# A change to a kernel

A Trainium2 kernel in raw Bass. Each change is traced through the code before it is run; then its result is given, and at the end why.

## The inputs

From the reference program:

~~~python
D_MODEL = 1024
BATCH = 1
SEQ = 1024
DEPTH = 2
DEC_BATCH = 1
DEC_SEQ = 64
PAST_LEN = 2048
CHUNK = 64
N_EVEN = (DEPTH + 1) // 2
N_ODD = DEPTH // 2
HEAD_DIM = 64
Q_BLOCK = 128
LN_EPS = 1e-5
ALPHA = (2 * DEPTH) ** 0.25
BETA = (8 * DEPTH) ** -0.25
D_FF = 4 * D_MODEL
A_HEADS = 8
A_KV_HEADS = 2
A_GROUP = A_HEADS // A_KV_HEADS
WINDOW = 128
WIN_CHUNKS = WINDOW // CHUNK
B_HEADS = 8
B_WIDTH = B_HEADS * HEAD_DIM
W_LORA = 64
A_LORA = 64
G_LORA = 128
B_COLS = 3 * B_WIDTH + W_LORA + A_LORA + G_LORA
RWKV_GN_EPS = 64e-5
C_HEADS = 4
C_VDIM = 2 * HEAD_DIM
C_WIDTH = C_HEADS * C_VDIM
D_HEADS = 8
D_KV_HEADS = 2
D_GROUP = D_HEADS // D_KV_HEADS
IDX_HEADS = 8
IDX_DIM = 64
TOPK_MAX = 256
EVEN_SPLIT = [A_HEADS * HEAD_DIM, A_KV_HEADS * HEAD_DIM, A_KV_HEADS * HEAD_DIM, B_COLS]
COLS_E = sum(EVEN_SPLIT)
COLS_O = sum(ODD_SPLIT)
D_MIX_E = A_HEADS * HEAD_DIM + B_WIDTH
D_MIX_O = C_WIDTH + D_HEADS * HEAD_DIM
kernel_name = 'chunk_streaming_hybrid_encoder_step'
~~~

The reference program's inputs, by name, type and shape:

~~~text
x_prompt: float32 [1, 1024, 1024]
x_sample: float32 [1, 64, 1024]
cache_a_k: float32 [1, 1, 128, 2, 64]
cache_a_v: float32 [1, 1, 128, 2, 64]
state_b_shift: float32 [1, 1, 1, 1792]
state_b_wkv: float32 [1, 1, 8, 64, 64]
cache_c_k: float32 [1, 1, 2048, 4, 2, 64]
cache_c_v: float32 [1, 1, 2048, 4, 128]
cache_d_k: float32 [1, 1, 2048, 2, 64]
cache_d_v: float32 [1, 1, 2048, 2, 64]
cache_d_kidx: float32 [1, 1, 2048, 64]
w_in_even: float32 [1, 1024, 2560]
sink_a: float32 [1, 8]
mu_b: float32 [1, 1792]
w0_b: float32 [1, 512]
w_up_b: float32 [1, 64, 512]
a0_b: float32 [1, 512]
a_up_b: float32 [1, 64, 512]
g_up_b: float32 [1, 128, 512]
k_k_b: float32 [1, 512]
k_a_b: float32 [1, 512]
r_k_b: float32 [1, 8, 64]
lnx_g_b: float32 [1, 512]
lnx_b_b: float32 [1, 512]
w_out_even: float32 [1, 1024, 1024]
w_in_odd: float32 [1, 1024, 2888]
lam_q1_c: float32 [1, 64]
lam_k1_c: float32 [1, 64]
lam_q2_c: float32 [1, 64]
lam_k2_c: float32 [1, 64]
subln_g_c: float32 [1, 128]
w_out_odd: float32 [1, 1024, 1024]
ln_mix_g: float32 [2, 1024]
ln_mix_b: float32 [2, 1024]
ln_ffn_g: float32 [2, 1024]
ln_ffn_b: float32 [2, 1024]
w_ff_up: float32 [2, 1024, 4096]
w_ff_down: float32 [2, 4096, 1024]
~~~

## The kernel

This version passes the check below. Parts that the changes do not touch are left out, as marked.

~~~python
import math
import numpy as np
# ... lines 3 to 12 stand in the diff
ACT = mybir.ActivationFunctionType
AX = mybir.AxisListType
D = 1024
KD = D // 128
TP = 1024
TS = 64
T = TP + TS
TB = T // 4
# ... lines 21 to 27 left out
FF = 4096
ALPHA = 4 ** 0.25
# ... lines 30 to 37 left out
ROWS = {}
# ... lines 39 to 41 left out
    ROWS[_n] = _at
# ... lines 43 to 53 left out
def constants():
# ... lines 55 to 69 left out
    for n in (1, 2, 4, 8, 16, 32):
        low = (p // (2 * n) == q // (2 * n)) & (p // n > q // n)
# ... lines 72 to 86 left out
class Steps:
    def __init__(self, nc, name, steps):
        self.sem, self.steps, self.at = nc.alloc_semaphore(name), list(steps), 0
    def step(self, name):
        assert self.steps[self.at % len(self.steps)] == name, (name, self.steps[self.at % len(self.steps)])
        self.at += 1
        return self.sem, 1
    def done(self, t, name):
        return t * len(self.steps) + self.steps.index(name) + 1
    def rounds(self, t):
        return t * len(self.steps)
def ds(start, n):
    return bass.ds(start, n) if not isinstance(start, int) else slice(start, start + n)
def repeat(engine, parts, body):
    for start, end in parts:
        if end - start == 1:
            body(start, start == 0)
        else:
            with engine.Fori(start, end) as i:
                body(i, False)
class Core:
    pass
def blocks4(ap):
    return ap.rearrange("p (b t) -> p b t", b=4)
def bank(m, b):
    return m.ps[:, b * 512:(b + 1) * 512]
def linear_out(m, buf):
# ... lines 114 to 168 stand in the diff
    return [(slot[:, 0:4], src[:, 0:4]), (slot[:, 4:8], src[:, 4:8])]
def grouped_columns(slot, w, base, a):
    return [(slot[:, :, 64 * g:64 * g + 64], w[:, :, base + 256 * g + 64 * a:base + 256 * g + 64 * a + 64])
# ... lines 172 to 194 stand in the diff
            if u == 1:
                return [(slot[:, :, 0:64], w[:, :, 2816:2880]), (slot[:, :, 64:128], w[:, :, 2816:2880])]
            if u == 3:
                return halves(slot[:, :, 0:8], w[:, :, 2880:2888])
            at = {0: 2048, 2: 2176}[u]
            return halves(slot, w[:, :, at:at + 128])
# ... lines 201 to 212 stand in the diff
def project_out(m, name, w, mixed, grouped):
# ... lines 214 to 255 stand in the diff
                for b in range(4):
                    at = 2048 + b * 512
                    last = nc.tensor.matmul(m.ps[:, at:at + TB], m.c("mean"), sq[:, k % 2, b * TB:(b + 1) * TB],
                                            start=(k == 0), stop=(k == 7), skip_group_check=True)
                last.then_inc(*P.step(f"v{k}"))
        @block.vector
# ... lines 262 to 269 stand in the diff
            for k in range(8):
                nc.vector.tensor_tensor(m.x[:, k, :], m.x[:, k, :], rstd, ALU.mult).then_inc(*V.step(f"n{k}"))
        @block.scalar
        def _(act):
            for k in range(8):
# ... lines 275 to 277 left out
                nc.scalar.activation(sq[:, k % 2], m.x[:, k, :], ACT.Square).then_inc(*A.step(f"s{k}"))
            act.wait_ge(P.sem, P.done(0, "v7"))
            nc.scalar.activation(blocks4(rstd), linear_out(m, 1), ACT.Sqrt,
                                 bias=m.eps(0)).then_inc(*A.step("std"))
            for k in range(8):
                act.wait_ge(V.sem, V.done(0, f"n{k}"))
                nc.scalar.activation(m.x[:, k, :], m.x[:, k, :], ACT.Identity, scale=m.col(gain + k),
                                     bias=m.col(shift + k)).then_inc(*A.step(f"g{k}"))
def start(m):
    nc, io = m.nc, m.io
# ... lines 288 to 292 left out
    sample = nc.alloc_semaphore("sample_loaded")
# ... lines 294 to 300 left out
    with nc.Block() as block:
        @block.sync
        def _(sp):
            sp.dma_start(m.const, io["consts"][:, 0:m.nconst]).then_inc(consts, 16)
            sp.dma_start(natural[:, 0:8, :], io["x_prompt"][0].rearrange("(t p) d -> p t d", p=128))\
              .then_inc(prompt, 16)
            sp.dma_start(natural[0:TS, 8, :], io["x_sample"][0]).then_inc(sample, 16)
        @block.scalar
        def _(act):
            act.wait_ge(cleared, 1)
            n = 0
            for name, src, count in by_rows:
                act.dma_start(rows[ROWS[name]:ROWS[name] + count, :],
                              src[0].rearrange("(k p) -> k p", p=128)).then_inc(params, 16)
# ... lines 315 to 319 left out
            for name, src in (("mixg", "ln_mix_g"), ("mixb", "ln_mix_b"), ("ffng", "ln_ffn_g"), ("ffnb", "ln_ffn_b")):
                act.dma_start(rows[ROWS[name]:ROWS[name] + 16, :],
                              io[src].rearrange("l (k p) -> (l k) p", p=128)).then_inc(params, 16)
# ... lines 323 to 357 left out
def window_attention(m):
    nc, io = m.nc, m.io
# ... lines 360 to 371 left out
    top, low, total, sink_e, inv = (st[:, 8 * n:8 * n + 8] for n in range(5))
# ... lines 373 to 377 left out
    with nc.Block() as block:
# ... lines 379 to 390 left out
            sp.dma_start(rows(io["a_k_p"]), out_rows[:, 0, :]).then_inc(stored, 16)
            sp.dma_start(rows(io["a_k_s"])[64:128], out_rows[0:64, 1, :]).then_inc(stored, 16)
            sp.wait_ge(stored, 16 * 6)
# ... lines 394 to 399 stand in the diff
                nc.tensor.transpose(bank(m, bk)[0:n, 0:128], src, m.c("ident")).then_inc(*pre.step(name))
            for t in range(9):
                n = 128 if t < 8 else TS
# ... lines 403 to 410 left out
        def _(dve):
            for t in range(9):
                n = 128 if t < 8 else TS
                dve.wait_ge(pre.sem, pre.done(0, f"v{t}"))
                nc.vector.tensor_copy(vn[0:n, t, :], bank(m, t % 4)[0:n, 0:128]).then_inc(*prev.step(f"v{t}"))
            for name, bk, dst in (("kc", 4, kct), ("k7", 5, out_rows[:, 0, :]), ("k8", 6, out_rows[0:64, 1, :])):
                dve.wait_ge(pre.sem, pre.done(0, name))
                n = dst.shape[0]
                nc.vector.tensor_copy(dst, bank(m, bk)[0:n, 0:128]).then_inc(*prev.step(name))
    P = Steps(nc, "a_pe", ["scores", "pt0", "pt1", "out", "turn"])
    V = Steps(nc, "a_dve", [f"logits{h}" for h in range(8)] + ["max", "top", "low", "pt1", "sum", "inv", "norm"])
# ... lines 422 to 424 left out
    with nc.Block() as block:
        def rounds(engine, body):
# ... lines 427 to 431 left out
        def _(act):
            def body(t, first, sample):
# ... lines 434 to 437 left out
                nc.scalar.activation(qz[0:64, 0:4, 0:n], qs[0:64], ACT.Copy, scale=SCALE).then_inc(*A.step("q0"))
# ... lines 439 to 441 left out
                act.wait_ge(V.sem, V.done(t, "low"))
# ... lines 443 to 449 left out
                if first:
                    nc.scalar.activation(pt[:, 0:4, 1, :], move[:, :, 1, :], ACT.Copy).then_inc(*A.step("pt0"))
# ... lines 452 to 455 left out
                else:
                    nc.scalar.activation(pt[:, 0:4], move, ACT.Copy).then_inc(*A.step("pt0"))
# ... lines 458 to 464 left out
        def _(dve):
            def body(t, first, sample):
                a, _, z = keys(first, sample)
                dve.wait_ge(P.sem, P.done(t, "scores"))
                for h in range(8):
                    at = h * 256
                    nc.vector.scalar_tensor_tensor(
                        out=logits[:, h, a * 128:z], in0=m.c("distA")[:, a * 128:z],
                        scalar=-2.0 ** (-(h + 1)), in1=m.ps[:, at + a * 128:at + z],
                        op0=ALU.mult, op1=ALU.add).then_inc(*V.step(f"logits{h}"))
# ... lines 475 to 480 left out
                nc.vector.tensor_scalar(low, inv, -1.0, None, ALU.mult).then_inc(*V.step("low"))
# ... lines 482 to 503 left out
        def _(pe):
# ... lines 505 to 512 left out
            def body(t, first, sample):
# ... lines 514 to 552 left out
def rwkv_prepare(m):
    nc, io = m.nc, m.io
# ... lines 555 to 567 left out
    sg, cum, before, tmp = (m.arena[:, w + n * T:w + n * T + T] for n in range(4))
# ... lines 569 to 572 left out
    loaded = nc.alloc_semaphore("b_weights_loaded")
# ... lines 574 to 578 left out
        def _(sp):
            sp.dma_start(wa_up[0:64], io["w_up_b"][0]).then_inc(loaded, 16)
            sp.dma_start(wa_up[64:128], io["a_up_b"][0]).then_inc(loaded, 16)
            sp.dma_start(m.g_up, io["g_up_b"][0]).then_inc(loaded, 16)
            sp.wait_ge(S.sem, S.done(0, "last"))
            for n, out in enumerate(("b_shift_p", "b_shift_s")):
                sp.dma_start(io[out][0, 0, 0].rearrange("(k p) -> k p", p=128), lastr[14 * n:14 * n + 14, :])                  .then_inc(stored, 16)
            sp.wait_ge(stored, 32)
# ... lines 587 to 593 left out
                last = nc.vector.tensor_tensor(edge[:, a:b, 1], m.cols[:, ROWS["shift"] + a:ROWS["shift"] + b],
                                               p[:, at:at + b - a, TP], ALU.subtract)
# ... lines 596 to 607 left out
            nc.vector.tensor_copy(lastr[0:28, :], bank(m, 0)[0:28, 0:128]).then_inc(*S.step("last"))
        @block.tensor
        def _(pe):
            pe.wait_ge(S.sem, S.done(0, "edge"))
            nc.tensor.transpose(bank(m, 0)[0:28, 0:128], lastc, m.c("ident")).then_inc(S2, 1)
# ... lines 613 to 616 left out
    V = Steps(nc, "b_dve", ["kk", "kk2", "cum", "before", "ak", "k", "rk", "rkk", "rnorm", "kkn", "bon", "b",
                            "A", "K", "B", "pc"])
# ... lines 619 to 668 left out
            dve.wait_ge(S.sem, S.done(0, "last"))
# ... lines 670 to 706 left out
def rwkv_chunks(m):
    nc, io = m.nc, m.io
    w = m.chunk_at
    slot = {}
    for name in ("R", "A", "B", "K", "V", "Vn", "Bn", "Kn", "X0", "XT0", "XT1", "LT", "LkT", "MbT", "MkT", "T1"):
        slot[name] = m.arena[:, w:w + 512]
# ... lines 713 to 718 left out
    src = {"R": p[:, 4:8, :], "A": m.kk, "B": m.a, "K": p[:, 8:12, :], "V": p[:, 12:16, :]}
    LEVELS = (2, 4, 8, 16, 32)
    pairs = (("L", "A", "B"), ("LT", "B", "A"), ("LkT", "K", "A"), ("MbT", "B", "R"), ("MkT", "K", "R"))
# ... lines 722 to 725 left out
    V = Steps(nc, "w_dve", ["copyR", "copyA", "L", "X1", "LT", "XT1m", "XT1", "LkT", "MbT", "MkT"]
              + sum([[f"T{n}"] + ([f"X{n}"] if n < 32 else []) + [f"XT{n}"] for n in LEVELS], [])
              + ["U", "SA", "Sadd", "S"])
# ... lines 729 to 738 left out
        def _(pool):
            for n in ("R", "A", "B", "K", "V", "S"):
                last = nc.gpsimd.memset(slot[n], 0.0)
            last.then_inc(cleared, 1)
# ... lines 743 to 846 left out
    with nc.Block() as block:
# ... lines 848 to 862 left out
        def _(act):
            def between(engine):
                act.wait_ge(st_turn, 2)
                act.wait_ge(stored, 32 * 4)
            over_chunks(act, chunk_scalar, between)
# ... lines 868 to 890 left out
        def _(sp):
            sp.wait_ge(V.sem, V.rounds(NCHUNK))
            sp.wait_ge(P.sem, P.rounds(NCHUNK))
# ... lines 894 to 904 left out
def rwkv_finish(m):
# ... lines 906 to 909 left out
    V = Steps(nc, "e_dve", ["mean", "centred", "rstd", "normal", "bonus", "gated"])
    A = Steps(nc, "e_act", ["square", "std", "affine"])
    y = m.y
    with nc.Block() as block:
# ... lines 914 to 919 left out
        def _(pe):
            for h in range(4):
                if h:
                    pe.wait_ge(V.sem, V.done(h - 1, "gated"))
                sums(0, m.c("heads"), y[:, h], "mean")
                sums(2048, m.g_up[:, h * 128:h * 128 + 128], m.p[:, 19, :], "gate")
                pe.wait_ge(A.sem, A.done(h, "square"))
                sums(0, m.c("heads"), sq, "var")
        @block.vector
        def _(dve):
            for h in range(4):
# ... lines 931 to 936 left out
                nc.vector.tensor_tensor(y[:, h], y[:, h], tmp, ALU.subtract).then_inc(*V.step("centred"))
# ... lines 938 to 942 left out
                nc.vector.tensor_tensor(y[:, h], y[:, h], m.p[:, m.bonus[h], :], ALU.add).then_inc(*V.step("bonus"))
# ... lines 944 to 948 left out
        def _(act):
            for h in range(4):
                act.wait_ge(V.sem, V.done(h, "centred"))
                nc.scalar.activation(sq, y[:, h], ACT.Square).then_inc(*A.step("square"))
                act.wait_ge(P.sem, P.done(h, "var"))
                nc.scalar.activation(blocks4(tmp), linear_out(m, 0), ACT.Sqrt, bias=m.eps(2), scale=1.0 / HD)\
                    .then_inc(*A.step("std"))
                act.wait_ge(V.sem, V.done(h, "normal"))
                nc.scalar.activation(y[:, h], y[:, h], ACT.Identity, scale=m.col(ROWS["lnxg"] + h),
                                     bias=m.col(ROWS["lnxb"] + h)).then_inc(*A.step("affine"))
def turn_rows(m):
    nc, io = m.nc, m.io
# ... lines 961 to 963 left out
    m.vd = m.arena[:, w:w + 9 * 128].rearrange("p (t c) -> p t c", t=9)
    w += 9 * 128
    m.wn = m.arena[:, w:w + 72].rearrange("p (t h) -> p t h", t=9)
    w += 72
    m.odd_work = w
    rows = m.arena[:, w:w + 2 * 704].rearrange("p (s c) -> p s c", s=2)
# ... lines 970 to 972 left out
    V = Steps(nc, "r_dve", ["v", "rest"])
    stored = [nc.alloc_semaphore(f"r_stored{s}") for s in range(2)]
    lam_p = nc.alloc_semaphore("lambda_products")
    lam_e = nc.alloc_semaphore("lambda_exps")
# ... lines 977 to 982 stand in the diff
                n, c = n_of(t), slice(t * 128, t * 128 + n_of(t))
                if t >= 2:
# ... lines 985 to 1000 left out
        def _(act):
            act.wait_ge(lam_p, 2)
# ... lines 1003 to 1008 stand in the diff
                    .then_inc(*A.step("k"))
        @block.vector
        def _(dve):
# ... lines 1012 to 1014 left out
            nc.vector.tensor_reduce(m.lam[:, 0:2], m.lam_in[:, 0:4:2, :], AX.X, ALU.add).then_inc(lam_p, 1)
            dve.wait_ge(lam_e, 1)
            nc.vector.tensor_tensor(m.lam[:, 2:3], m.lam[:, 0:1], m.lam[:, 1:2], ALU.subtract).then_inc(lam_p, 1)
            dve.wait_ge(lam_p, 3)
            nc.vector.tensor_scalar(m.lam[:, 3:4], m.lam[:, 2:3], LAM_INIT, -1.0, ALU.add, ALU.mult)\
                .then_inc(lam_p, 1)
            for t in range(9):
                n, b = n_of(t), 3 * (t % 2)
# ... lines 1023 to 1028 stand in the diff
                nc.vector.tensor_copy(rows[0:n, t % 2, 512:640], r[0:n, 0:128])
                nc.vector.tensor_copy(m.vd[0:n, t, :], r[0:n, 128:256])
                nc.vector.tensor_copy(rows[0:n, t % 2, 640:704], r[0:n, 256:320])
# ... lines 1032 to 1034 left out
        def _(sp):
            for t in range(9):
                n = n_of(t)
                def out(name):
                    o = io[name + ("_p" if t < 8 else "_s")][0, 0]
                    if len(o.shape) == 4:
                        o = o.rearrange("s h m d -> s (h m d)")
                    elif len(o.shape) == 3:
# ... lines 1043 to 1046 left out
                for name, src in (("c_k", rows[0:n, t % 2, 0:512]), ("c_v", m.vn[0:n, t, :]),
                                  ("d_k", rows[0:n, t % 2, 512:640]), ("d_v", m.vd[0:n, t, :]),
                                  ("d_kidx", rows[0:n, t % 2, 640:704])):
                    sp.dma_start(out(name), src).then_inc(stored[t % 2], 16)
            sp.wait_ge(stored[0], 16 * 5 * 5)
            sp.wait_ge(stored[1], 16 * 5 * 4)
def odd_attention(m):
    nc, io = m.nc, m.io
    w = m.odd_work
    def room(n):
        nonlocal w
        w += n
        assert w <= m.limit, w
        return m.arena[:, w - n:w]
# ... lines 1061 to 1084 left out
    relu = probs[:, 0:2048].rearrange("p (s k) -> p s k", s=4)
    low, inv, best, lam_rows = small[:, 0:2], small[:, 8:16], small[:, 16:24], small[:, 24:25]
    total = small[:, 32:48].rearrange("p (s c) -> p s c", s=2)
    top = small[:, 48:50]
    PT_BANK, TURN_BANK, OUT_BANK = 5, 4, 7
    mix = room(128)
    idle = m.om[:, 5:6]
    class Family:
        def __init__(self, name, units):
            self.units, self.rounds = units, 0
            self.V = {h: Steps(nc, f"{name}_dve{h}", ["max", "low"]) for h in units}
            self.N = Steps(nc, f"{name}_norm", ["inv", "lam", "part", "norm"])
            self.Q = {h: Steps(nc, f"{name}_q{h}", ["q"]) for h in units}
            self.E = {h: Steps(nc, f"{name}_exp{h}", ["exp"]) for h in units}
            self.P = {h: Steps(nc, f"{name}_scores{h}", ["scores"]) for h in units}
            self.O = {h: Steps(nc, f"{name}_out{h}", ["out"]) for h in units}
# ... lines 1101 to 1103 left out
    loaded, fresh = nc.alloc_semaphore("cache_loaded"), nc.alloc_semaphore("cache_fresh")
    index_q, index_made, index_relu, index_read = (
        nc.alloc_semaphore(f"index_{n}") for n in ("queries", "made", "relu", "read"))
    summed, joined = nc.alloc_semaphore("index_summed"), nc.alloc_semaphore("index_joined")
    corner, selected = nc.alloc_semaphore("index_corner"), nc.alloc_semaphore("index_selected")
    rows_made, rows_turned = nc.alloc_semaphore("outputs_turned"), nc.alloc_semaphore("outputs_moved")
    ready = nc.alloc_semaphore("o_ready")
# ... lines 1111 to 1114 left out
        def _(pool):
            for a in (q.rearrange("p h q -> p (h q)"), q_s, qi.rearrange("p h q -> p (h q)"),
                      qi_s.rearrange("p b q -> p (b q)"), on_d):
                nc.gpsimd.memset(a, 0.0)
        @block.sync
        def _(sp):
            c = io["consts"]
            sp.dma_start(probs[:, 0:TP], c[:, CONST["distP"][0]:CONST["distP"][0] + TP]).then_inc(dist_loaded, 16)
            sp.dma_start(both, c[:, CONST["both"][0]:CONST["both"][0] + 128]).then_inc(dist_loaded, 16)
            sp.dma_start(on[:, 0, 0:128], c[:, CONST["corner"][0]:CONST["corner"][0] + 128]).then_inc(dist_loaded, 16)
            sp.wait_ge(free, 1)
            sp.dma_start(probs, c[:, CONST["distS"][0]:CONST["distS"][0] + LS]).then_inc(dist_loaded, 16)
# ... lines 1127 to 1152 left out
    def queries(qt, kind):
# ... lines 1154 to 1156 left out
        tiles = -(-t.nk // 128)
# ... lines 1158 to 1161 left out
        t.load = t.sample and kind == "C"
        t.ahead = 4 if t.load else 0
        t.per = len(t.f.units) * len(t.groups) + t.ahead
# ... lines 1165 to 1175 left out
        t.pieces = [(s, b, n) for s in range(heads) for b, n in t.blocks]
# ... lines 1177 to 1181 left out
    def scores(pe, t, i, h):
# ... lines 1183 to 1190 left out
        first = 0 if t.sample else TP - 128 - t.qt * 128
# ... lines 1192 to 1223 left out
        at, width = (0, 128) if t.sample else (h * 128, 128) if t.kind == "C" else (h * 64, 64)
# ... lines 1225 to 1241 left out
        if after and h in after[0].f.units and not after[0].load:
# ... lines 1243 to 1250 left out
        if after and h in after[0].f.units and after[0].load:
# ... lines 1252 to 1255 left out
    def load_queries(act, t, i, h):
# ... lines 1257 to 1260 left out
        src = flat(p[:, ds(i + t.qtile, 1), t.cols])
# ... lines 1262 to 1279 left out
        act.wait_ge(t.f.V[h].sem, t.f.V[h].done(r, "low"))
# ... lines 1281 to 1284 left out
    def move_group(act, t, i, h, local, a, z):
        act.wait_ge(turned, i * t.per + (t.turned + local + 1))
        full = min(z, t.nk // 128)
        src = bank(m, bank_of(t, local, i)).rearrange("p (t q) -> p t q", t=4)
# ... lines 1289 to 1301 left out
    def normalise(dve, t, i):
        r = i + t.round
        N, last = t.f.N, t.f.units[-1]
# ... lines 1305 to 1319 left out
        o, dst = bank(m, OUT_BANK), on[:, t.number % 2, :]
        def scaled(out, src, by):
# ... lines 1322 to 1336 left out
    def turn_outputs(pe, t):
# ... lines 1338 to 1340 left out
        src = on_d if t.sample and t.kind == "D" else on[:, t.number % 2, :]
# ... lines 1342 to 1350 left out
    def move_outputs(act, t):
        act.wait_ge(rows_made, t.number + 1)
        src = heads4(bank(m, TURN_BANK))[:, :, 0:t.n]
# ... lines 1354 to 1479 left out
    with nc.Block() as block:
        @block.tensor
        def _(pe):
            for before, run in runs:
# ... lines 1484 to 1491 left out
                def body(t, i, after):
                    for h in t.f.units:
                        unit_tensor(pe, t, i, h, after)
# ... lines 1495 to 1497 left out
        def _(act):
            for before, run in runs:
# ... lines 1500 to 1510 left out
                def body(t, i, after):
# ... lines 1512 to 1528 left out
        def _(dve):
            for before, run in runs:
# ... lines 1531 to 1537 left out
                def body(t, i, after):
                    for h in t.f.units[1:]:
                        maximum(dve, t, i, h)
                    if after:
                        maximum(dve, *after, 0)
                    normalise(dve, t, i)
                    if t.topk:
                        select(dve, t.topk, t.done, i)
# ... lines 1546 to 1548 left out
        def _(sp):
# ... lines 1550 to 1555 left out
            for h in range(2):
                sp.dma_start(cache_rows[:, :, 64 * h:64 * h + 64], ki).then_inc(loaded, 16)
            sp.wait_ge(index_made, sample_index.base + len(sample_index.pieces))
            sp.dma_start(cache_rows, ck[:, :, 0:128]).then_inc(loaded, 16)
            sp.dma_start(v_s[:, 0:NPT, :], cv[:, :, 0:128]).then_inc(loaded, 16)
            with sp.Fori(1, 4) as i:
                sp.wait_ge(g.P[0].sem, i)
                sp.dma_start(cache_rows, ck[:, :, ds(i * 128, 128)]).then_inc(loaded, 16)
                sp.wait_ge(g.O[0].sem, i)
                sp.dma_start(v_s[:, 0:NPT, :], cv[:, :, ds(i * 128, 128)]).then_inc(loaded, 16)
            sp.wait_ge(g.P[0].sem, 4)
            sp.dma_start(cache_rows, io["cache_d_k"][0, 0].rearrange("(t p) g d -> p t (g d)", p=128))\
              .then_inc(loaded, 16)
            sp.wait_ge(g.O[0].sem, 4)
            sp.dma_start(v_s[:, 0:NPT, :], io["cache_d_v"][0, 0].rearrange("(t p) g d -> p t (g d)", p=128))\
              .then_inc(loaded, 16)
def diff_finish(m):
# ... lines 1573 to 1575 left out
    gain = m.arena[:, w + 2 * T:w + 2 * T + 129]
    ones = gain[:, 1:129]
    P, V, A = Steps(nc, "f_pe", ["sum"]), Steps(nc, "f_dve", ["rstd", "normal"]), Steps(nc, "f_act", ["sq", "std"])
    ready = nc.alloc_semaphore("f_ready")
    with nc.Block() as block:
        @block.tensor
        def _(pe):
            pe.wait_ge(ready, 1)
            for h in range(4):
                pe.wait_ge(A.sem, A.done(h, "sq"))
                for b in range(4):
                    last = nc.tensor.matmul(m.ps[:, b * 512:b * 512 + TB], ones, sq[:, b * TB:(b + 1) * TB],
                                            start=True, stop=True)
                last.then_inc(*P.step("sum"))
        @block.scalar
        def _(act):
            for h in range(4):
                nc.scalar.activation(sq, m.p[:, h, :], ACT.Square).then_inc(*A.step("sq"))
                act.wait_ge(P.sem, P.done(h, "sum"))
                if h:
                    act.wait_ge(V.sem, V.done(h - 1, "normal"))
                nc.scalar.activation(blocks4(rstd), linear_out(m, 0), ACT.Sqrt, bias=m.eps(0)).then_inc(*A.step("std"))
        @block.vector
        def _(dve):
            nc.vector.memset(ones, 1.0 / 128)
            nc.vector.tensor_scalar(gain[:, 0:1], m.col(ROWS["subln"]), 1.0 - LAM_INIT, None, ALU.mult)\
                .then_inc(ready, 1)
            dve.wait_ge(ready, 1)
# ... lines 1604 to 1609 left out
def store(m):
    nc, io = m.nc, m.io
# ... lines 1612 to 1614 left out
    with nc.Block() as block:
        @block.tensor
        def _(pe):
            for t in range(9):
                n = 128 if t < 8 else TS
                if t >= 2:
                    pe.wait_ge(moved, t - 1)
                for k in range(8):
                    at = (t % 2) * 1024 + k * 128
                    last = nc.tensor.transpose(m.ps[0:n, at:at + 128], m.x[:, k, t * 128:t * 128 + n], m.c("ident"))
                last.then_inc(turned, 1)
        @block.vector
        def _(dve):
            for t in range(9):
                n = 128 if t < 8 else TS
                dve.wait_ge(turned, t + 1)
                if t >= 2:
                    dve.wait_ge(stored[t % 2], 16 * (t // 2))
                nc.vector.tensor_copy(rows[0:n, t % 2, :], m.ps[0:n, (t % 2) * 1024:(t % 2) * 1024 + 1024])\
                    .then_inc(moved, 1)
        @block.sync
        def _(sp):
            for t in range(9):
                sp.wait_ge(moved, t + 1)
                out = io["y_prompt"][0, t * 128:t * 128 + 128] if t < 8 else io["y_sample"][0]
                sp.dma_start(out, rows[0:128 if t < 8 else TS, t % 2, :]).then_inc(stored[t % 2], 16)
            sp.wait_ge(stored[0], 16 * 5)
            sp.wait_ge(stored[1], 16 * 4)
def build(nc, io, until=99):
# ... lines 1644 to 1650 stand in the diff
        at[0] += n
        return m.arena[:, at[0] - n:at[0]]
    m.nconst = CONST["distP"][0]
    m.const = room(m.nconst)
    m.cols = room(128)
    m.sink = room(8)
    m.lam_in = room(256).rearrange("p (v d) -> p v d", v=4)
    m.lam = room(8)
    m.om = room(8)
# ... lines 1660 to 1665 stand in the diff
    m.work = after_x
# ... lines 1667 to 1673 stand in the diff
    m.work += 512
    rwkv_prepare(m)
# ... lines 1676 to 1699 stand in the diff
        "g_up_b", "k_k_b", "k_a_b", "r_k_b", "lnx_g_b", "lnx_b_b", "w_out_even", "w_in_odd", "lam_q1_c", "lam_k1_c",
        "lam_q2_c", "lam_k2_c", "subln_g_c", "w_out_odd", "ln_mix_g", "ln_mix_b", "ln_ffn_g", "ln_ffn_b",
        "w_ff_up", "w_ff_down"]
_OUTS = [("y_prompt", (1, TP, D)), ("y_sample", (1, TS, D)),
# ... lines 1704 to 1713 left out
    arrays, io = {}, {}
# ... lines 1715 to 1717 left out
        io[name] = nc.dram_tensor(f"in_{name}", a.shape, F32, kind="ExternalInput").ap()
    arrays["in_consts"] = constants()
    io["consts"] = nc.dram_tensor("in_consts", (128, NCONST), F32, kind="ExternalInput").ap()
    for name, shape in _OUTS:
        io[name] = nc.dram_tensor(f"out_{name}", shape, F32, kind="ExternalOutput").ap()
# ... lines 1723 to 1725 left out
~~~

## The check

Each version is built for the chip and then run in the instruction-level simulator with its race detector on. The run must end, and the outputs must be finite and agree with the reference within bounds. A version can fail by a data race, a semaphore race, a deadlock, NaN or inf, wrong values, a read of memory that it has not written, or a refusal by the build. The simulator fills memory that was never written with NaN and refuses most reads of bytes that still belong to an earlier tile.

## Change 1, to the kernel above

~~~diff
--- before.py
+++ after.py
@@ -3,10 +3,7 @@
 import concourse.bass as bass
 from concourse import mybir
 F32 = mybir.dt.float32
-F16 = mybir.dt.float16
-BF16 = mybir.dt.bfloat16
-F16 = mybir.dt.float16
-BF16 = mybir.dt.bfloat16
+F32R = mybir.dt.float32r
 F16 = mybir.dt.float16
 BF16 = mybir.dt.bfloat16
 ALU = mybir.AluOpType
@@ -114,55 +111,119 @@
     return m.ps[:, buf * 2048:(buf + 1) * 2048].rearrange("p (b t) -> p b t", b=4)[:, :, 0:TB]
 def heads4(ap):
     return ap.rearrange("p (h c) -> p h c", h=4)
-def linear(m, name, tiles, pieces, loads, ndma, parts, rhs, evacuate, on_vector=False):
+SLOTS = 4
+HIGHS = 2
+RING = (SLOTS + HIGHS) * 1024
+def rounded(m, ap):
+    size = math.prod(ap.shape[1:])
+    key = (ap.offset, size)
+    if key not in m.rounded:
+        m.rounded[key] = m.nc.alloc_sbuf_tensor_at(f"rounded_{ap.offset}_{size}", [128, size], F32R,
+                                                   offset=m.arena_at + 4 * ap.offset)
+    whole = m.rounded[key][:, 0:size]
+    return whole if len(ap.shape) == 2 else whole.rearrange("p (k c) -> p k c", k=ap.shape[1])
+class Ring:
+    def __init__(self, m):
+        nc, self.m = m.nc, m
+        self.loaded = [nc.alloc_semaphore(f"weights_loaded{s}") for s in range(SLOTS)]
+        self.weights_high = nc.alloc_semaphore("weights_high")
+        self.weights_split = nc.alloc_semaphore("weights_split")
+        self.used = nc.alloc_semaphore("weights_used")
+        self.freed = nc.alloc_semaphore("linear_freed")
+        self.x_high, self.x_split = nc.alloc_semaphore("operand_high"), nc.alloc_semaphore("operand_split")
+        self.next = (0, 0, 0, 0)
+    def begin(self, at, ndma, pieces, tiles):
+        self.pieces, self.loads, self.operands, self.tiles = self.next
+        self.ndma = ndma
+        self.next = (self.pieces + pieces, self.loads + pieces // SLOTS * ndma * 16,
+                     self.operands + 8, self.tiles + tiles)
+        arena = self.m.arena
+        self.low = arena[:, at:at + SLOTS * 1024].rearrange("p (s k c) -> p s k c", s=SLOTS, k=8)
+        self.high = arena[:, at + SLOTS * 1024:at + RING].rearrange("p (s k c) -> p s k c", s=HIGHS, k=8)
+        return self
+    def load(self, sp, at, u, first, pairs):
+        if not first or u >= SLOTS:
+            sp.wait_ge(self.used, at + (self.pieces + u + 1 - SLOTS))
+        for dst, src in pairs(self.low[:, u % SLOTS]):
+            sp.dma_start(dst, src).then_inc(self.loaded[u % SLOTS], 16)
+    def split(self, dve, at, fills, u, first):
+        nc, m = self.m.nc, self.m
+        low, high = self.low[:, u % SLOTS], self.high[:, u % HIGHS]
+        dve.wait_ge(self.loaded[u % SLOTS], fills * 16 * self.ndma + (self.loads + (u // SLOTS + 1) * 16 * self.ndma))
+        if not first or u >= HIGHS:
+            dve.wait_ge(self.used, at + (self.pieces + u + 1 - HIGHS))
+        nc.vector.tensor_copy(rounded(m, high), low).then_inc(self.weights_high, 1)
+        dve.wait_ge(self.weights_high, at + (self.pieces + u + 1))
+        nc.vector.tensor_tensor(rounded(m, low), low, rounded(m, high), ALU.subtract).then_inc(self.weights_split, 1)
+    def multiply(self, pe, at, u, x_high, x_low, ready=None):
+        nc, m = self.m.nc, self.m
+        pe.wait_ge(self.weights_split, at + (self.pieces + u + 1))
+        low, high = self.low[:, u % SLOTS], self.high[:, u % HIGHS]
+        for k in range(8):
+            if ready:
+                ready(k)
+            terms = ((high, x_high), (high, x_low), (low, x_high))
+            for n, (w, x) in enumerate(terms):
+                for b in range(4):
+                    out = (u % 2) * 2048 + b * 512
+                    last = nc.tensor.matmul(
+                        m.ps[:, out:out + TB], rounded(m, w)[:, k, :], rounded(m, x(k))[:, b * TB:(b + 1) * TB],
+                        start=(k == 0 and n == 0), stop=(k == 7 and n == 2), skip_group_check=True)
+        last.then_inc(self.used, 1)
+def linear(m, name, tiles, loads, ndma, parts, operand, evacuate, on_vector=False):
     nc = m.nc
-    per = 4 if pieces == 1 else 2
+    per = 4
     rounds = tiles // per
-    each = per * pieces // 4
-    ring = m.arena[:, m.ring:m.ring + 4096].rearrange("p (s k c) -> p s k c", s=4, k=8)
-    loaded = [nc.alloc_semaphore(f"{name}_loaded{s}") for s in range(4)]
-    used = nc.alloc_semaphore(f"{name}_used")
-    freed = nc.alloc_semaphore(f"{name}_freed")
-    inner = nc.alloc_semaphore(f"{name}_inner")
+    ring = m.linears.begin(m.ring, ndma, tiles, tiles)
+    high = m.high.rearrange("p (k t) -> p k t", k=8)
     with nc.Block() as block:
         @block.sync
         def _(sp):
             def fill(i, first):
-                for c in range(per * pieces):
-                    if not first or c >= 4:
-                        sp.wait_ge(used, i * per * pieces + c - 3)
-                    for dst, src in loads(i, c // pieces, c % pieces, ring[:, c % 4]):
-                        sp.dma_start(dst, src).then_inc(loaded[c % 4], 16)
+                for u in range(per):
+                    ring.load(sp, i * per, u, first, lambda slot: loads(i, u, slot))
             repeat(sp, parts, fill)
         @block.tensor
         def _(pe):
             def multiply(i, first):
                 for u in range(per):
                     if not first or u >= 2:
-                        pe.wait_ge(freed, i * per + u - 1)
-                    for c in range(pieces):
-                        g = u * pieces + c
-                        pe.wait_ge(loaded[g % 4], (i * each + g // 4 + 1) * 16 * ndma)
-                        for b in range(4):
-                            at = (u % 2) * 2048 + b * 512
-                            for k in range(8):
-                                last = nc.tensor.matmul(
-                                    m.ps[:, at:at + TB], ring[:, g % 4, k, :],
-                                    rhs(c * 8 + k)[:, b * TB:(b + 1) * TB],
-                                    start=(c == 0 and k == 0), stop=(c == pieces - 1 and k == 7),
-                                    skip_group_check=True)
-                        last.then_inc(used, 1)
+                        pe.wait_ge(ring.freed, i * per + (ring.tiles + u - 1))
+                    ready = (lambda k: pe.wait_ge(ring.x_split, ring.operands + k + 1)) if first and u == 0 else None
+                    ring.multiply(pe, i * per, u, lambda k: high[:, k, :], operand, ready)
             repeat(pe, [(0, 1), (1, rounds)], multiply)
-        def leave(engine):
-            def tile(i, first):
+        def leave(engine, i, u):
+            engine.wait_ge(ring.used, i * per + (ring.pieces + u + 1))
+            evacuate(engine, i * per + u, linear_out(m, u % 2)).then_inc(ring.freed, 1)
+        @block.scalar
+        def _(act):
+            for k in range(8):
+                nc.scalar.activation(rounded(m, high[:, k, :]), operand(k), ACT.Copy).then_inc(ring.x_high, 1)
+            if not on_vector:
+                repeat(act, [(0, 1), (1, rounds)], lambda i, first: [leave(act, i, u) for u in range(per)])
+        @block.vector
+        def _(dve):
+            def body(i, first):
                 for u in range(per):
-                    engine.wait_ge(used, (i * per + u + 1) * pieces)
-                    evacuate(engine, i * per + u, linear_out(m, u % 2), inner).then_inc(freed, 1)
-            repeat(engine, [(0, 1), (1, rounds)], tile)
-        if on_vector:
-            block.vector(leave)
-        else:
-            block.scalar(leave)
+                    ring.split(dve, i * per, i, u, first)
+                    if first and u == 0:
+                        for k in range(8):
+                            dve.wait_ge(ring.x_high, ring.operands + k + 1)
+                            nc.vector.tensor_tensor(rounded(m, operand(k)), operand(k), rounded(m, high[:, k, :]),
+                                                    ALU.subtract)\
+                                .then_inc(ring.x_split, 1)
+                    if on_vector and not (first and u == 0):
+                        if u:
+                            leave(dve, i, u - 1)
+                        else:
+                            leave(dve, i - 1, per - 1)
+            repeat(dve, [(0, 1), (1, rounds)], body)
+            if on_vector:
+                leave(dve, rounds - 1, per - 1)
+def join(m, pool, joined):
+    high = m.high.rearrange("p (k t) -> p k t", k=8)
+    for k in range(8):
+        m.nc.gpsimd.tensor_tensor(m.x[:, k, :], rounded(m, m.x[:, k, :]), rounded(m, high[:, k, :]), ALU.add).then_inc(joined, 1)
 def weight_view(w):
     return w.rearrange("(k p) c -> p k c", p=128)
 def halves(slot, src):
@@ -172,23 +233,23 @@
             for g in range(2)]
 def project_even(m):
     w = weight_view(m.io["w_in_even"][0])
-    def loads(i, u, c, slot):
+    def loads(i, u, slot):
         if isinstance(i, int) and i == 0:
             return grouped_columns(slot, w, 0, u)
         if isinstance(i, int):
             at = (512, 640, 2304, 2432)[u]
             return halves(slot, w[:, :, at:at + 128])
         return halves(slot, w[:, :, ds(i * 512 + (256 + 128 * u), 128)])
-    def evacuate(act, tile, out, inner):
+    def evacuate(act, tile, out):
         return m.nc.scalar.activation(blocks4(tile_of(m.p, tile)), out, ACT.Copy)
-    linear(m, "in0", 20, 1, loads, 2, [(0, 1), (1, 4), (4, 5)], lambda k: m.x[:, k, :], evacuate)
+    linear(m, "in0", 20, loads, 2, [(0, 1), (1, 4), (4, 5)], lambda k: m.x[:, k, :], evacuate)
 def tile_of(p, tile):
     if isinstance(tile, int):
         return p[:, tile, :]
     return p[:, ds(tile, 1), :].rearrange("p a t -> p (a t)")
 def project_odd(m):
     w = weight_view(m.io["w_in_odd"][0])
-    def loads(i, u, c, slot):
+    def loads(i, u, slot):
         if isinstance(i, int) and i == 3:
             return grouped_columns(slot, w, 1536, u)
         if isinstance(i, int) and i == 5:
@@ -201,12 +262,12 @@
         if isinstance(i, int) and i == 4:
             return halves(slot, w[:, :, 2304 + 128 * u:2304 + 128 * u + 128])
         return halves(slot, w[:, :, ds(i * 512 + 128 * u, 128)])
-    def evacuate(act, tile, out, inner):
+    def evacuate(act, tile, out):
         return m.nc.scalar.activation(blocks4(tile_of(m.p, tile)), out, ACT.Copy)
-    linear(m, "in1", 24, 1, loads, 2, [(0, 1), (1, 3), (3, 4), (4, 5), (5, 6)], lambda k: m.x[:, k, :],
+    linear(m, "in1", 24, loads, 2, [(0, 1), (1, 3), (3, 4), (4, 5), (5, 6)], lambda k: m.x[:, k, :],
            evacuate)
 def add_residual(m):
-    def evacuate(dve, tile, out, inner):
+    def evacuate(dve, tile, out):
         x = blocks4(tile_of(m.x, tile))
         return m.nc.vector.scalar_tensor_tensor(out=x, in0=x, scalar=ALPHA, in1=out, op0=ALU.mult, op1=ALU.add)
     return evacuate
@@ -214,42 +275,116 @@
     rows = w.rearrange("(k p) c -> p k c", p=128)
     plain = 4 - grouped
     by_group = w[128 * grouped:128 * grouped + 512, :].rearrange("(g a d) c -> g d a c", g=2, a=4)
-    def loads(i, u, c, slot):
+    def loads(i, u, slot):
         cols = ds(i * 512 + 128 * u, 128)
         return [(slot[0:64, grouped:grouped + 4], by_group[0][:, :, cols]),
                 (slot[64:128, grouped:grouped + 4], by_group[1][:, :, cols]),
                 (slot[:, plain:plain + 4], rows[:, plain:plain + 4, cols])]
-    linear(m, name, 8, 1, loads, 3, [(0, 1), (1, 2)], lambda k: mixed[k], add_residual(m), on_vector=True)
+    linear(m, name, 8, loads, 3, [(0, 1), (1, 2)], mixed, add_residual(m), on_vector=True)
 def mlp(m, layer):
+    nc = m.nc
+    QUARTERS = FF // D
     up = weight_view(m.io["w_ff_up"][layer])
-    down = m.io["w_ff_down"][layer].rearrange("(q k p) c -> q p k c", k=8, p=128)
-    hidden = m.arena[:, m.work:m.work + 32 * T].rearrange("p (f t) -> p f t", f=32)
-    def square(act, tile, out, inner):
-        h = tile_of(hidden, tile)
-        m.nc.scalar.activation(blocks4(h), out, ACT.Relu).then_inc(inner, 1)
-        act.wait_ge(inner, 1)
-        act.wait_ge(inner, tile + 1)
-        return m.nc.scalar.activation(h, h, ACT.Square)
-    m.ring = m.work + 32 * T
-    linear(m, f"up{layer}", 32, 1, lambda i, u, c, slot: halves(slot, up[:, :, ds(i * 512 + 128 * u, 128)]), 2,
-           [(0, 1), (1, 8)], lambda k: m.x[:, k, :], square)
-    linear(m, f"down{layer}", 8, 4,
-           lambda i, u, c, slot: halves(slot, down[c][:, :, ds(i * 256 + 128 * u, 128)]), 2,
-           [(0, 1), (1, 4)], lambda k: hidden[:, k, :], add_residual(m), on_vector=True)
-def layer_norm(m, name, gain, shift):
+    down = m.io["w_ff_down"][layer].rearrange("(r p) c -> p r c", p=128)
+    w = m.work
+    m.acc, high, hidden, hidden_high = (m.arena[:, w + n * 8 * T:w + (n + 1) * 8 * T]
+                                        .rearrange("p (k t) -> p k t", k=8) for n in range(4))
+    assert w + 32 * T + RING <= m.limit
+    ring = m.linears.begin(w + 32 * T, 2, 64, 0)
+    relu, added, squared, hidden_rounded, hidden_split, scaled = m.mlp_sems
+    had = layer * FF // 128
+    scaled_before = layer * 8
+    quarters = [(0, 1), (1, QUARTERS)]
+    with nc.Block() as block:
+        @block.sync
+        def _(sp):
+            def fill(q, first):
+                for u in range(8):
+                    ring.load(sp, q * 16, u, first,
+                              lambda slot: halves(slot, up[:, :, ds(q * D + 128 * u, 128)]))
+                for u in range(8):
+                    ring.load(sp, q * 16, 8 + u, first,
+                              lambda slot: halves(slot, down[:, ds(q * 8, 8), 128 * u:128 * u + 128]))
+            repeat(sp, quarters, fill)
+        @block.gpsimd
+        def _(pool):
+            for k in range(8):
+                nc.gpsimd.tensor_scalar(m.acc[:, k, :], m.x[:, k, :], ALPHA, None, ALU.mult).then_inc(scaled, 1)
+        @block.tensor
+        def _(pe):
+            def multiply(q, first):
+                for u in range(8):
+                    if u >= 2:
+                        pe.wait_ge(relu, q * 8 + (had + u - 1))
+                    elif not first:
+                        pe.wait_ge(added, q * 8 + (had + u - 1))
+                    ready = (lambda k: pe.wait_ge(ring.x_split, ring.operands + k + 1)) if first and u == 0 else None
+                    ring.multiply(pe, q * 16, u, lambda k: high[:, k, :], lambda k: m.x[:, k, :], ready)
+                for u in range(8):
+                    if u >= 2:
+                        pe.wait_ge(added, q * 8 + (had + u - 1))
+                    else:
+                        pe.wait_ge(relu, q * 8 + (had + 7 + u))
+                    ready = (lambda k: pe.wait_ge(hidden_split, q * 8 + (had + k + 1))) if u == 0 else None
+                    ring.multiply(pe, q * 16, 8 + u, lambda k: hidden_high[:, k, :], lambda k: hidden[:, k, :], ready)
+            repeat(pe, quarters, multiply)
+        @block.scalar
+        def _(act):
+            for k in range(8):
+                nc.scalar.activation(rounded(m, high[:, k, :]), m.x[:, k, :], ACT.Copy).then_inc(ring.x_high, 1)
+            def square(q, first):
+                for u in range(8):
+                    act.wait_ge(ring.used, q * 16 + (ring.pieces + u + 1))
+                    nc.scalar.activation(blocks4(hidden[:, u, :]), linear_out(m, u % 2), ACT.Relu)\
+                        .then_inc(relu, 1)
+                    act.wait_ge(relu, q * 8 + (had + u + 1))
+                    nc.scalar.activation(hidden[:, u, :], hidden[:, u, :], ACT.Square).then_inc(squared, 1)
+            repeat(act, quarters, square)
+        @block.vector
+        def _(dve):
+            def split_hidden(q, u):
+                dve.wait_ge(squared, q * 8 + (had + u + 1))
+                nc.vector.tensor_copy(rounded(m, hidden_high[:, u, :]), hidden[:, u, :]).then_inc(hidden_rounded, 1)
+                dve.wait_ge(hidden_rounded, q * 8 + (had + u + 1))
+                nc.vector.tensor_tensor(rounded(m, hidden[:, u, :]), hidden[:, u, :],
+                                        rounded(m, hidden_high[:, u, :]),
+                                        ALU.subtract).then_inc(hidden_split, 1)
+            def add(q, u):
+                dve.wait_ge(ring.used, q * 16 + (ring.pieces + 9 + u))
+                acc = blocks4(m.acc[:, u, :])
+                nc.vector.tensor_tensor(acc, acc, linear_out(m, u % 2), ALU.add).then_inc(added, 1)
+            def body(q, first):
+                for u in range(16):
+                    ring.split(dve, q * 16, q * 4, u, first)
+                    if first and u == 0:
+                        for k in range(8):
+                            dve.wait_ge(ring.x_high, ring.operands + k + 1)
+                            dve.wait_ge(scaled, scaled_before + k + 1)
+                            nc.vector.tensor_tensor(rounded(m, m.x[:, k, :]), m.x[:, k, :], rounded(m, high[:, k, :]),
+                                                    ALU.subtract).then_inc(ring.x_split, 1)
+                    if 1 <= u <= 8:
+                        split_hidden(q, u - 1)
+                    elif u:
+                        add(q, u - 9)
+                    elif not first:
+                        add(q - 1, 7)
+            repeat(dve, quarters, body)
+            add(QUARTERS - 1, 7)
+def layer_norm(m, name, gain, shift, source=None):
     nc = m.nc
     P = Steps(nc, f"{name}_pe", ["mean"] + [f"v{k}" for k in range(8)])
     V = Steps(nc, f"{name}_dve", [f"c{k}" for k in range(8)] + ["rstd"] + [f"n{k}" for k in range(8)])
     A = Steps(nc, f"{name}_act", [f"s{k}" for k in range(8)] + ["std"] + [f"g{k}" for k in range(8)])
     sq = m.arena[:, m.work:m.work + 2 * T].rearrange("p (s t) -> p s t", s=2)
     rstd = m.arena[:, m.work + 2 * T:m.work + 3 * T]
+    source = m.x if source is None else source
     with nc.Block() as block:
         @block.tensor
         def _(pe):
             for b in range(4):
                 for k in range(8):
                     last = nc.tensor.matmul(m.ps[:, b * 512:b * 512 + TB], m.c("mean"),
-                                            m.x[:, k, b * TB:(b + 1) * TB], start=(k == 0), stop=(k == 7))
+                                            source[:, k, b * TB:(b + 1) * TB], start=(k == 0), stop=(k == 7))
             last.then_inc(*P.step("mean"))
             for k in range(8):
                 pe.wait_ge(A.sem, A.done(0, f"s{k}"))
@@ -262,8 +397,8 @@
         def _(dve):
             dve.wait_ge(P.sem, P.done(0, "mean"))
             for k in range(8):
-                x = blocks4(m.x[:, k, :])
-                nc.vector.tensor_tensor(x, x, linear_out(m, 0), ALU.subtract).then_inc(*V.step(f"c{k}"))
+                nc.vector.tensor_tensor(blocks4(m.x[:, k, :]), blocks4(source[:, k, :]), linear_out(m, 0),
+                                        ALU.subtract).then_inc(*V.step(f"c{k}"))
             dve.wait_ge(A.sem, A.done(0, "std"))
             nc.vector.reciprocal(rstd, rstd).then_inc(*V.step("rstd"))
             dve.wait_ge(V.sem, V.done(0, "rstd"))
@@ -394,6 +529,7 @@
         @block.gpsimd
         def _(pool):
             nc.gpsimd.memset(qz, 0.0)
+            join(m, pool, m.joined)
         @block.tensor
         def _(pe):
             def turn(bk, src, n, name):
@@ -977,6 +1113,9 @@
     WSCALE = SCALE * 8 ** -0.5
     n_of = lambda t: 128 if t < 8 else TS
     with nc.Block() as block:
+        @block.gpsimd
+        def _(pool):
+            join(m, pool, m.joined)
         @block.tensor
         def _(pe):
             for t in range(9):
@@ -1003,6 +1142,8 @@
             nc.scalar.activation(m.lam[:, 0:2], m.lam[:, 0:2], ACT.Exp).then_inc(lam_e, 1)
             for t in range(9):
                 act.wait_ge(P.sem, P.done(t, "k"))
+                if t == 0:
+                    act.wait_ge(m.joined, 8 + 1)
                 if t >= 2:
                     act.wait_ge(stored[t % 2], 16 * 5 * (t // 2))
                 nc.scalar.activation(rows[0:n_of(t), t % 2, 0:512], bank(m, 3 * (t % 2))[0:n_of(t), :], ACT.Copy)\
@@ -1023,6 +1164,8 @@
                 dve.wait_ge(P.sem, P.done(t, "v"))
                 nc.vector.tensor_copy(m.vn[0:n, t, :], bank(m, b + 1)[0:n, :]).then_inc(*V.step("v"))
                 dve.wait_ge(P.sem, P.done(t, "rest"))
+                if t == 0:
+                    dve.wait_ge(m.joined, 8 + 1)
                 if t >= 2:
                     dve.wait_ge(stored[t % 2], 16 * 5 * (t // 2))
                 r = bank(m, b + 2)
@@ -1644,7 +1787,9 @@
     m = Core()
     m.nc, m.io = nc, io
     columns = 53200
+    m.arena_at = (nc.sbuf_base + 31) // 32 * 32
     m.arena = nc.alloc_sbuf_tensor("arena", [128, columns], F32)
+    m.rounded = {}
     m.ps = nc.alloc_psum_tensor("psum", [128, 4096], F32)
     at = [0]
     def room(n):
@@ -1660,6 +1805,10 @@
     m.c = lambda name: m.const[:, CONST[name][0]:CONST[name][0] + CONST[name][1]]
     m.eps = lambda n: m.c("eps")[:, n:n + 1]
     m.col = lambda n: m.cols[:, n:n + 1]
+    m.linears = Ring(m)
+    m.joined = nc.alloc_semaphore("x_joined")
+    m.mlp_sems = [nc.alloc_semaphore(f"mlp_{n}") for n in ("relu", "added", "squared", "hidden_high", "hidden_split", "scaled")]
+    room(-at[0] % 8)
     m.x = room(KD * T).rearrange("p (k t) -> p k t", k=KD)
     after_x = at[0]
     m.limit = columns
@@ -1667,7 +1816,8 @@
     start(m)
     m.p = m.arena[:, after_x:after_x + 21 * T].rearrange("p (k t) -> p k t", k=21)
     m.work = after_x + 21 * T
-    m.ring = m.work
+    m.ring, m.high = m.work, m.arena[:, columns - 8 * T:columns]
+    assert m.ring + RING <= columns - 8 * T
     project_even(m)
     window_attention(m)
     m.state = m.arena[:, m.work:m.work + 512]
@@ -1676,24 +1826,27 @@
     rwkv_chunks(m)
     rwkv_finish(m)
     m.ring = m.work
-    project_out(m, "out0", io["w_out_even"][0], [m.p[:, k, :] for k in range(8)], 0)
+    project_out(m, "out0", io["w_out_even"][0], lambda k: m.p[:, k, :], 0)
     layer_norm(m, "ln0", ROWS["mixg"], ROWS["mixb"])
     m.work = after_x
     mlp(m, 0)
-    layer_norm(m, "ln1", ROWS["ffng"], ROWS["ffnb"])
+    m.work += 8 * T
+    layer_norm(m, "ln1", ROWS["ffng"], ROWS["ffnb"], m.acc)
     m.p = m.arena[:, after_x:after_x + 24 * T].rearrange("p (k t) -> p k t", k=24)
     m.work = after_x + 24 * T
     m.ring = m.work
+    assert m.ring + RING <= columns - 8 * T
     project_odd(m)
     turn_rows(m)
     odd_attention(m)
     diff_finish(m)
     m.ring = m.work
-    project_out(m, "out1", io["w_out_odd"][0], [m.p[:, k, :] for k in (0, 1, 2, 3, 12, 13, 14, 15)], 4)
+    project_out(m, "out1", io["w_out_odd"][0], lambda k: m.p[:, k if k < 4 else 8 + k, :], 4)
     layer_norm(m, "ln2", ROWS["mixg"] + 8, ROWS["mixb"] + 8)
     m.work = after_x
     mlp(m, 1)
-    layer_norm(m, "ln3", ROWS["ffng"] + 8, ROWS["ffnb"] + 8)
+    m.work += 8 * T
+    layer_norm(m, "ln3", ROWS["ffng"] + 8, ROWS["ffnb"] + 8, m.acc)
     store(m)
 _INS = ["x_prompt", "x_sample", "cache_a_k", "cache_a_v", "state_b_shift", "state_b_wkv", "cache_c_k", "cache_c_v",
         "cache_d_k", "cache_d_v", "cache_d_kidx", "w_in_even", "sink_a", "mu_b", "w0_b", "w_up_b", "a0_b", "a_up_b",
~~~

### Trace

1. The hunks in order:
   - F32R is added.
   - `rounded` makes float32r aliases of arena bytes. `Ring` holds global semaphores, 4 low slots and 2 high slots, 6144 columns in all.
   - `linear` is rewritten as three products per k. `join` is new.
   - The projections lose the argument `c`.
   - `mlp` becomes four quarters with `acc`, `high`, `hidden`, `hidden_high`.
   - `layer_norm` gains `source`.
   - `join` is added to the blocks of `window_attention` and `turn_rows`, with waits on `m.joined`.
   - `build` adds alignment, `m.high`, asserts and `m.acc` sources.

2. Do the aliases hit the right bytes? `offset=m.arena_at + 4 * ap.offset` follows `(nc.sbuf_base + 31) // 32 * 32`, taken just before the arena is allocated. `ap.offset` counts elements in the row. `m.high` starts at 53200-8704=44496. Its k=1 slice starts at 45584. `room(-at[0] % 8)` makes `m.x` start at a multiple of 8, and 1088 and 1024 are multiples of 8 too. The key holds offset and size, so each name is made once. A slot of shape [128,8,128] gives size 1024 and is viewed back with k=8. The shapes fit.

3. Are the matmuls legal? Each output is `m.ps[:, out:out + TB]`, 272 fp32 in a bank of 512. Both operands are float32r, written by `tensor_copy`, `tensor_tensor` or `activation` through a float32r view. `start` falls once per bank (k=0, n=0), `stop` at k=7, n=2. Four banks are open at once, one group in each, so no `first_mm` clears another group's bits; the Trainium skill's PSUM page puts the zero region at one bank.

4. Ring counts, in0: pieces=0, loads=0.
   - Piece 0: `split` waits `loaded[0]` at 32, two DMAs.
   - Piece 4 (i=1,u=0): load waits `used` >= 4+0+1-4=1, piece 0 done. Split waits 1·32+32=64.
   - Last, i=4,u=3: load waits 16, split waits 4·32+32=160.

   The next base is 20//4·32=160 loads, 20 pieces. For out0 with ndma=3, the first wait is 160+48=208, the last 256. The mlp base is 256 and it adds 16·32. All bases agree.

5. Can `high` be overwritten while PE reads it? Piece u waits `used` >= pieces+u-1, meaning piece u-2 is complete. The first two pieces of a block have no wait, but the previous block is closed. The low slot's in-place write comes after `weights_high`, and PE waits for `weights_split`. DMA refills wait for `used`. That covers each hazard.

6. Does the DVE order deadlock in `project_out`? Trip 0: split(0), eight operand splits. u=1: split(1) needs `used` >= base, already true, then leave(0). u=2: split(2) needs piece 0, then leave(1). PE at tile 2 waits `freed` >= tiles+1, from leave(0), which precedes split(2). Trip 1,u=0: split(4) needs piece 2, then leave(0,3). PE tile 3 needs leave(1) and split(3), both earlier. The last tile is left after the loop. No cycle. With ACT leaving, the eight copies come before the first leave and depend on nothing in PE.

7. Operand split: ACT reads `operand(k)` into high, then DVE waits `x_high` >= operands+k+1 and writes low in place. PE waits `x_split` for each k in the first tile only; later tiles follow in program order. Each `begin` adds 8, and each linear or mlp increments exactly 8. The residual in `project_out` uses `m.x`, whereas the low parts are in `m.p`, which is not needed after that.

8. `mlp` PSUM: up tile 0 of q=1 waits `added` >= 8+had-1=7: tile 6, same half, read out. Tile 1 waits 8: tile 7. Down tile 0 waits `relu` at 7, tile 1 at 8. Down tile 2 waits `added` >= 1. DVE does add(0,0) at its iteration 9, right after split(9); down tile 2 needs split(10), which waits for pieces through 8. add(q-1,7) comes after split(q*16), which needs only `used` of the down tile 6. Progress holds. At q=3 the last add follows the loop. Layer 1 has had=32, matching 4·8.

9. Hidden: could ACT overwrite `hidden[:,0]` for q=1 while PE reads it for down in q=0? ACT waits `used` >= 16+1, and PE matmuls complete in program order, so all of down 0 is finished. Relu→Square has a wait on `relu`, Square→copy on `squared`, copy→subtract on `hidden_rounded`. PE waits `hidden_split` for each k at u==0. split_hidden(7) sits at iteration 8, after split(8), which needs only pieces 0 to 6. That gives no cycle.

10. `acc`: Pool writes it from `m.x` before DVE changes `m.x`, by `scaled >= scaled_before + k + 1` with base 8 in layer 1. The DVE adds on the same tile in successive quarters are linked through `added`, PE and `used`. `layer_norm` gets `m.acc`, and `m.work += 8 * T` keeps `sq` and `rstd` off it. It writes full `m.x` from `source`, after PE's mean.

11. Who restores `m.x` after in0 and in1? `join` adds low and high back, before out0 and out1 read it as the residual. The loss is near fp32 rounding, and the omitted low·low product is small of the same kind. out0's own use of `m.high` comes after the first join. In `window_attention` the join shares a block with buffers such as vn and kct, whose addresses are left out; they begin at `m.work`=after_x+22848, some 9400 columns below 44496 at the largest after_x.

12. `turn_rows` is tighter. The asserts give after_x+26112+6144 <= 44496, so after_x <= 12240. If `m.vn` takes 4608 columns (its line is left out), rows start at after_x+26112+4608+1152+72, at most 44184, ending at most 45592. high[0] covers 44496 to 45584. Is `wait_ge(m.joined, 8 + 1)` enough? The first call leaves 8, and the ninth increment says k=0 is joined. Both writers, ACT "k" and DVE "rest", wait before their first write at t=0; later t follow. Rows could touch high[1] only if after_x were exactly 12240; the constant's width is left out. vn, vd and wn end below 44496. The wait fits high[0], with this narrow uncertainty.

13. `project_out` indices: `k if k < 4 else 8 + k` gives 0–3, 12–15, the old list. `down[:, ds(q * 8, 8), ...]` selects rows q·1024 on, matching hidden tiles 8q to 8q+7. Semaphore bases need no clears.

14. Weighing: every traced hazard is closed by a wait. The riskiest new access is the write of `rows` over `m.high` in `turn_rows`, closed by `act.wait_ge(m.joined, 8 + 1)` and its DVE twin. What remains open is that narrow edge, how the builder takes overlapping float32r aliases, and top-k sensitivity to slight rounding. The forecast is that the version passes.

Verdict before the run: it passes the check (chance of passing: 77 in 100).

### Result

The version read memory that it had not written, or went out of bounds.

~~~text
RuntimeError: Attempt to read data for sbuf tensor arena (id: 6) accessed memory that's potentially conflicting with
  - rounded_41192_1024_8958 (line 121, 
~~~

## Trying a fix

The message refuses an `arena` read over bytes that belong to `rounded_41192_1024`, allocated at line 121 in `rounded`; the rest is cut. Size 1024 marks a weight slot. In `project_odd` the last piece, i=5, u=3, loads only `slot[:, :, 0:8]`. Its low slot 3 last held i=4, u=3, and `split` rewrote that slot through the float32r alias. Columns 8 to 127 of each k therefore still belong to the alias when `nc.vector.tensor_copy(rounded(m, high), low)` reads the whole slot through `arena`. The offset agrees: 41192 - 3·1024 - 24·1088 = 12008, a possible `after_x` under the 12240 bound. The in-place `split` set this off. The piece must fill its slot with two DMAs. Columns 2696:2816 repeat the weights that the old kernel left there. Other printed loads fill their slots.

~~~diff
--- before.py
+++ after.py
@@ -257,5 +257,5 @@
                 return [(slot[:, :, 0:64], w[:, :, 2816:2880]), (slot[:, :, 64:128], w[:, :, 2816:2880])]
             if u == 3:
-                return halves(slot[:, :, 0:8], w[:, :, 2880:2888])
+                return [(slot[:, :, 0:8], w[:, :, 2880:2888]), (slot[:, :, 8:128], w[:, :, 2696:2816])]
             at = {0: 2048, 2: 2176}[u]
             return halves(slot, w[:, :, at:at + 128])
~~~

Both DMAs together write all 128 columns of all eight k through `arena`, so in the low slot the copy and the subtraction read only bytes of `arena`. The count stays at `ndma` = 2 and no space is added. The spare output rows keep their former values, up to the split's rounding. The remaining risk lies in left-out reads of partly written buffers in the odd layer, where alias bytes may remain, and in top-k rounding. A pass is likelier than not. Chance of passing: 76 in 100.

The patched version passed the check.

The run confirms that filling slot 3 for the last piece removes the refusal and that nothing hidden behind it fails; the patched version was not run on a chip. The patch cures the fault: each byte that `split` reads there is now written by that piece's own DMAs. The split, the ring and the count of two DMAs stay. It gives up the short load, moving 120 more columns per k. That their products are spare is inferred, since the lines that read that tile are left out. If they are spare, the patch is needed for the check's rule of ownership and changes no value that is used. Splitting and multiplying only the eight loaded columns is another place to mend, which no run tested.

## Why change 1 failed

The rule is the message's: in most reads, bytes last written through one tensor may not be read through another that overlaps it. Before the change, DMAs wrote `ring` and matmuls read it, all through `arena`, so a short refill left stale columns but no second owner.

On a chip (not run) the stale bytes are old low parts. A weight column feeds only its own output partition, so partitions 0 to 7 stay right. The others were already products of stale weights in the passing kernel.

The trace in hindsight. Step 5 went wrong. It said "DMA refills wait for `used`. That covers each hazard", which assumed that each refill covers the slot. Step 4 counted DMAs and never their columns, and its sample trips came from in0 and out0, not from round 5 of in1. The short load in `project_odd` is printed, beside a `split` that reads and rewrites all 128 columns.

Step 2 settled the alias addresses but not who owned the bytes. Step 14 left "overlapping float32r aliases" open without following one slot through two fills. The patched version passed, so the waits, the bases and the top-k rounding that step 14 weighed held under the check.

A smaller slip: step 6 gives split(1) a wait on `used` in trip 0, but `if not first or u >= HIGHS` skips it. Step 11 compares only where the buffers start, not where they end. The edge that step 12 left open does not arise: with slot 3 as the slot in the message, `after_x` is 12008, not 12240.

To carry over. When a change makes a reused load buffer be rewritten in place through an alias tensor, list the columns that each refill writes against those that the next reader takes. A partial refill that was harmless under one name is, in most reads, refused under two when the next reader takes columns that it left unwritten and the other name wrote last.
